# A change to a kernel

A Trainium2 kernel in Tile for eight cores. Each change is traced through the code before it is run; then its result is given, and at the end why.

## The inputs

From the reference program:

~~~python
D_MODEL = 1024
BATCH = 1
SEQ = 2048
DEPTH = 1
CHUNK = 64
WINDOW = 128
WINDOW_CHUNKS = WINDOW // CHUNK
N_Q_HEADS = 8
N_KV_HEADS = 2
Q_PER_KV = N_Q_HEADS // N_KV_HEADS
HEAD_DIM = 64
ATTN_WIDTH = N_Q_HEADS * HEAD_DIM
KV_WIDTH = N_KV_HEADS * HEAD_DIM
SSM_WIDTH = D_MODEL // 2
SSM_GROUP = 16
SSM_GROUPS = SSM_WIDTH // SSM_GROUP
SSM_STATE = 64
DT_MIN = 1e-3
DT_MAX = 1e-1
N_BRANCHES = 2
IN_WIDTH = ATTN_WIDTH + 2 * KV_WIDTH + SSM_WIDTH + N_BRANCHES * D_MODEL
D_FF = 2816
CONV_WIDTH = 3
REL_BUCKETS = 32
REL_MAX_DIST = 128
RMS_EPS = 1e-6
NEG_INF = -1e30
kernel_name = "hybrid_swa_sink_s5_convffn_block"
~~~

The reference program's inputs, by name, type and shape, before any split over the cores:

~~~text
x: bfloat16 [1, 2048, 1024]
w_in: bfloat16 [1, 1024, 3328]
attn_sinks: bfloat16 [1, 8]
w_attn_branch: bfloat16 [1, 512, 1024]
lam_re: bfloat16 [1, 32, 64]
lam_im: bfloat16 [1, 32, 64]
log_dt: bfloat16 [1, 32]
ssm_b_re: bfloat16 [1, 32, 64, 16]
ssm_b_im: bfloat16 [1, 32, 64, 16]
ssm_c_re: bfloat16 [1, 32, 16, 64]
ssm_c_im: bfloat16 [1, 32, 16, 64]
ssm_d: bfloat16 [1, 512]
w_glu: bfloat16 [1, 512, 512]
b_glu: bfloat16 [1, 512]
w_ssm_branch: bfloat16 [1, 512, 1024]
w_out: bfloat16 [1, 1024, 1024]
rel_bias: bfloat16 [32, 8]
norm_mix: bfloat16 [1, 1024]
norm_ffn: bfloat16 [1, 1024]
w_up: bfloat16 [1, 1024, 5632]
conv_w: bfloat16 [1, 3, 5632]
conv_b: bfloat16 [1, 5632]
w_down: bfloat16 [1, 2816, 1024]
norm_final: bfloat16 [1024]
~~~

## The kernel

This version passes the check below. Parts that the changes do not touch are left out, as marked.

~~~python
import math
import ml_dtypes
import numpy as np
import concourse.bass as bass
from concourse import mybir
from concourse import replica_groups as rgp
from concourse.libnrt import CoreAddress
ALL = ("core_a", "core_b", "hbm")
BF = mybir.dt.bfloat16
F32 = mybir.dt.float32
ALU = mybir.AluOpType
ACT = mybir.ActivationFunctionType
AX = mybir.AxisListType
ET = mybir.EngineType
D = 1024
KT = 8
TOK = 256
DFF = 2816
FT = 22
EPS = 1e-6
NEG = -1e30
T = 8
NCH = 256
GROUP = [list(range(8))]
def input_shard_spec():
    return {
        "x": (None, ALL, None),
        "lam_re": (None, ALL, None),
        "lam_im": (None, ALL, None),
        "log_dt": (None, ALL),
        "ssm_b_re": (None, ALL, None, None),
        "ssm_b_im": (None, ALL, None, None),
        "ssm_c_re": (None, ALL, None, None),
        "ssm_c_im": (None, ALL, None, None),
        "ssm_d": (None, ALL),
    }
def _t5_bucket(rel):
    nb, max_exact = 16, 8
    bucket = (rel > 0).astype(np.int32) * nb
    n = np.abs(rel)
    large = max_exact + (
        np.log(np.maximum(n, 1) / max_exact) / np.log(128 / max_exact) * (nb - max_exact)
    ).astype(np.int32)
    large = np.minimum(large, nb - 1)
    return bucket + np.where(n < max_exact, n, large)
def _bc(ap, axis, n):
    a = ap.unsqueeze(axis)
    shape = list(a.shape)
    shape[axis] = n
    return a.broadcast_to(shape)
def kernel(tc, ins, outs):
    nc = tc.nc
    out = outs[0]
    A = {k: ins[k][tuple(slice(None) for _ in ins[k].shape)] for k in ins}
# ... lines 55 to 68 left out
    bias_dram = nc.dram_tensor("bias_scratch", [64, 8, 320], BF)
    from contextlib import ExitStack
    with ExitStack() as es:
# ... lines 72 to 78 left out
        def sb(name, shape, dt=F32):
            return cp.tile(shape, dt, name=name)
        def mb(name, shape, dt=F32):
            return mp.tile(shape, dt, name=name)
        def pst(shape, dt=F32, name="pt"):
            return ps.tile(shape, dt, name=name, tag="ps")
        def wk(shape, dt=F32, tag="wk", bufs=2):
            return cur[0].tile(shape, dt, name=tag, tag=tag, bufs=bufs)
        man = es.enter_context(ExitStack())
        man.enter_context(tc.manual_schedule(engines={ET.PE, ET.DVE, ET.Activation, ET.SP, ET.Pool}))
        NP = 9
# ... lines 90 to 99 left out
        nc.scalar.dma_start(out=ident, in_=ident_t[:, :])
        nc.sync.dma_start(out=x_sb[:, 0, :], in_=xv[:, 0, :])
        nc.sync.dma_start(out=x_sb[:, 1, :], in_=xv[:, 1, :])
        nc.scalar.dma_start(out=vec_n[:], in_=A["norm_mix"].rearrange("o (k p) -> (o k) p", p=128))
        ldv = A["log_dt"][0:1, :].rearrange("o (a b) -> o b a", b=2)
# ... lines 105 to 138 left out
        def wchunk(view, pool=None, **kw):
            w = (pool or wp).tile([128, 2048], BF, name="w", **(kw or dict(tag="w")))
            k = view.shape[1]
            nc.sync.dma_start(out=w[:].rearrange("p (k n) -> p k n", k=k), in_=view)
            return w[:].rearrange("p (k n) -> p k n", k=k)
        win_v = A["w_in"][0].rearrange("(k p) n -> p k n", p=128)
        def win_chunk(c):
            return wchunk(win_v[:, :, c * 256 : (c + 1) * 256])
# ... lines 147 to 149 left out
        w_u = [win_chunk(3)]
        nc.sync.dma_start(out=lam_re[:], in_=A["lam_re"][0].rearrange("(a b) p -> (b p) a", b=2))
        nc.sync.dma_start(out=lam_im[:], in_=A["lam_im"][0].rearrange("(a b) p -> (b p) a", b=2))
        w_u.append(win_chunk(4))
        w_q0 = wchunk(win_v[:, 0:4, 0:512])
        nc.sync.dma_start(out=br[:], in_=A["ssm_b_re"][0].rearrange("(a b) p c -> (b p) a c", b=2))
        nc.sync.dma_start(out=bi[:], in_=A["ssm_b_im"][0].rearrange("(a b) p c -> (b p) a c", b=2))
        c2 = mb("c2", [64, 2, 2, 64], BF)
        for j, nm in enumerate(("ssm_c_re", "ssm_c_im")):
            v = A[nm][0].rearrange("g c p -> (g c) p")
            for dup in range(2):
                nc.sync.dma_start(out=c2[:, j, dup, :], in_=v)
        w_q = [w_q0, wchunk(win_v[:, 4:8, 0:512])]
        w_g = [win_chunk(5)]
        dsk = mb("dsk", [64, 1], BF)
        nc.sync.dma_start(out=dsk[:], in_=A["ssm_d"].rearrange("o c -> c o"))
        w_g.append(win_chunk(6))
        sink_b = mb("sink_b", [128, 8], BF)
        nc.sync.dma_start(out=sink_b[:], in_=A["attn_sinks"][0:1, :].broadcast_to([128, 8]))
        nc.sync.dma_start(out=vec_m[0:8, :], in_=A["norm_ffn"].rearrange("o (k p) -> (o k) p", p=128))
        nc.sync.dma_start(out=vec_m[8:12, :], in_=A["b_glu"].rearrange("o (k p) -> (o k) p", p=128))
        cv_n = sb("cv_n", [44, 4, 128], BF)
        nc.sync.dma_start(out=cv_n[:, 0:3, :], in_=A["conv_w"][0].rearrange("j (k p) -> k j p", p=128))
        nc.sync.dma_start(out=cv_n[:, 3, :], in_=A["conv_b"].rearrange("o (k p) -> (o k) p", p=128))
        def rstd_of(ss, ss_b, name):
            r = sb(name, [128, 1])
            dve.tensor_scalar(r[:], ss, ss_b, D * EPS, ALU.add, ALU.add)
            pool_e.tensor_tensor(r[:], r[:], mhalf[:], ALU.pow)
            return r
        wz = pst([128, 512])
        def pe_warm(n):
            for _ in range(n):
                pe.matmul(wz[:], zz[:, 0:128], zz[:], start=True, stop=True)
# ... lines 183 to 202 left out
        TWO_PI = 6.283185
        MAGIC = 12582912.0
# ... lines 205 to 207 left out
        xg = wk([128, KT * TOK], F32, "xg", 1)[:].rearrange("p (k t) -> p k t", k=KT)
        def x_hi(eng, k):
            src = xps[k // 4][:, k % 4, :]
            if eng is act:
                act.activation(xh[:, k, :], src, ACT.Copy, scale=gmix[:, k : k + 1])
            else:
                dve.tensor_scalar(xh[:, k, :], src, gmix[:, k : k + 1], None, ALU.mult)
        for k in range(4, 8):
# ... lines 216 to 228 left out
        KO = (4, 0, 5, 1, 6, 2, 7, 3)
        K4 = (4, 5, 6, 7, 0, 1, 2, 3)
        def k_mm(lo, ks, first, last):
            for k in ks:
                pe.matmul(k_ps[:], w_kv[:, k, 0:128], (xh, xl)[lo][:, k, :], start=first == (lo, k), stop=last == (lo, k))
        k_mm(0, KO[:5], (0, 4), None)
        for t in range(2):
# ... lines 236 to 246 left out
        def x_g(k):
            act.activation(xg[:, k, :], xps[k // 4][:, k % 4, :], ACT.Copy, scale=gmix[:, k : k + 1])
        def x_lo(k):
            pool_e.tensor_tensor(xl[:, k, :], xg[:, k, :], xh[:, k, :], ALU.subtract)
        def h_t(eng, k):
            eng.tensor_tensor(hT[:, k, :], xg[:, k, :], rrow[:], ALU.mult)
        for k in K4:
            x_g(k)
# ... lines 255 to 265 left out
        def u_mm(c):
            ups.extend(pst([128, TOK]) for _ in range(2))
            for k in (KO, K4)[c]:
                for m in (2 * c, 2 * c + 1):
                    pe.matmul(
                        ups[m][:], w_u[c][:, k, (m % 2) * 128 : (m % 2) * 128 + 128], (xh, hT)[c][:, k, :],
                        start=k == 4, stop=k == 3,
                    )
        def u_out(m):
            for hf in range(2):
                H = slice(64 * hf, 64 * hf + 64)
                src = ups[m][H, :].rearrange("p (c j s) -> p s j c", j=4, s=2)
                rsc = rrow[H, :].rearrange("p (c j s) -> p s j c", j=4, s=2)
                for s_ in range(2):
                    dst = u_send[64 * (1 - s_) : 64 * (1 - s_) + 64, 2 * m + hf]
                    if m < 2:
                        dve.tensor_tensor(dst, src[:, s_], rsc[:, s_], ALU.mult)
                    else:
                        act.activation(dst, src[:, s_], ACT.Copy)
        u_mm(0)
        bp = pst([8, 320])
# ... lines 287 to 347 left out
        ES, EC = rot[:, 0], rot[:, 1]
        tick = mb("tick", [1, 16], BF)
        nc.sync.dma_start(out=tick[:, 0:8], in_=u_send[0:1, 7, 3, 0:8])
        k_recv = mb("k_recv", [128, 8, 128], BF)
        v_recv = mb("v_recv", [64, 8, 128], BF)
        coll = ExitStack()
        cc = coll.enter_context(
            tc.collective(replica_groups=GROUP, shared_outs=[u_recv[:], k_recv[:], v_recv[:]], sems=2)
        )
        s_u, s_kv = cc.sems
        inc_u = cc.remote_dma_broadcast_einops(
            u_recv[:].rearrange("p r s c -> p r (s c)"),
            u_send.rearrange("p r s c -> p r (s c)"),
# ... lines 361 to 379 left out
        for ri in range(2):
            ctp = pst([128, 64], BF)
            pe.transpose(ctp[:], c2[:, ri].rearrange("p a b -> p (a b)"), ident[0:64, 0:64])
            for b in range(2):
                P = slice(64 * b, 64 * b + 64)
# ... lines 385 to 388 left out
        def q_mm(m):
            p = pst([128, TOK])
            for j in range(2 * KT):
                k = j % KT
                src = (xh, xl)[j // KT]
                lw = w_qp[:, k, m].rearrange("p kv d -> p (kv d)")
                pe.matmul(p[:], lw, src[:, k, :], start=j == 0, stop=j == 2 * KT - 1)
            return p
        def q_out(m, p):
            qf = wk([128, TOK], F32, "qf", 4)
            dve.scalar_tensor_tensor(qf[:], p[:], 0.125, rrow[:], ALU.mult, ALU.mult)
            act.activation(qT[:, 0, m, :], qf[:], ACT.Copy)
            return qf
        def q_lo(m, qf):
            pool_e.tensor_tensor(qT[:, 1, m, :], qf[:], qT[:, 0, m, :], ALU.subtract)
# ... lines 404 to 409 left out
        def att_mm(t):
            lg = [pst([128, 4, 128]) for _ in range(2)]
            lgs[t] = lg
            for m in range(4):
                for n, (qi, ki) in enumerate(((0, 0), (1, 0), (0, 1))):
                    for c in range(2):
                        for kv in range(2):
                            R = slice(64 * kv, 64 * kv + 64)
# ... lines 418 to 422 left out
        def att_max(t):
            ls = wk([128, KT * TOK], F32, "xg", 1)[:, 0:1024] if t == 0 else wk([128, 1024], F32, "ls1", 1)[:]
            ls = ls.rearrange("p (h k) -> p h k", h=8)
            lg = lgs[t]
# ... lines 427 to 437 left out
        def att_exp(t, hs):
            pb, ls = pbs[t]
            for h_ in hs:
                act.activation(
                    pb[:, h_, :], ls[:, h_, :], ACT.Exp, bias=mx[:, t, h_ : h_ + 1],
                    accum_out=sm[:, t, h_ : h_ + 1],
                )
            if 7 in hs:
                act.activation(esk[:, t, :], esk[:, t, :], ACT.Exp)
        def att_norm(t):
            pb = pbs[t][0]
            dve.tensor_tensor(sm[:, t, :], sm[:, t, :], esk[:, t, :], ALU.add)
            dve.tensor_scalar(sm[:, t, :], sm[:, t, :], 0.5, None, ALU.mult)
            dve.reciprocal(sm[:, t, :], sm[:, t, :])
            for h_ in range(8):
                dve.tensor_scalar(pb[:, h_, :], pb[:, h_, :], sm[:, t, h_ : h_ + 1], None, ALU.mult)
        def att_tr(t):
            pb = pbs[t][0]
            p1 = pst([128, 8, 128], BF)
            for h_ in range(8):
                pe.transpose(p1[:, h_, :], pb[:, h_, :], ident)
            pt1 = wk([128, 8, 128], BF, "pt1", 2)
            dve.tensor_copy(pt1[:], p1[:])
            return pt1
        def att_out(t, pt1):
            o = pst([128, 4, 128])
            for kv in range(2):
                C = slice(64 * kv, 64 * kv + 64)
                for c in range(2):
                    for m in range(4):
                        pe.matmul(
                            o[C, m, 64 * c : 64 * c + 64], v_sb[:, 2 * t + c, C],
                            pt1[:, 4 * kv + m, 64 * c : 64 * c + 64], start=True, stop=True,
                        )
            dve.tensor_copy(attnT[:, :, t * 128 : (t + 1) * 128], o[:])
        gates = mb("gates", [128, 16, TOK], BF)
        def gate(m):
            p = pst([128, TOK])
            w = w_g[m // 2]
            for k in range(KT):
                pe.matmul(p[:], w[:, k, (m % 2) * 128 : (m % 2) * 128 + 128], hT[:, k, :], start=k == 0, stop=k == KT - 1)
            act.activation(gates[:, m, :], p[:], ACT.Tanh, scale=0.5)
# ... lines 480 to 500 left out
        def fill():
            if fills:
                fills.pop(0)()
# ... lines 504 to 549 left out
        qps = [q_mm(m) for m in range(3)]
        inc_kv = cc.remote_dma_broadcast_einops(
            k_recv[:], k_send[:].rearrange("p a b -> p (a b)"), remote_sem=s_kv, repeat="R p f -> S p R f"
        )
        inc_kv += cc.remote_dma_broadcast_einops(
            v_recv[:], v_send[:], remote_sem=s_kv, repeat="R p f -> S p R f"
        )
        nc.sync.dma_start(out=tick[:, 8:16], in_=k_send[0:1, 1, 0:8])
        w_g += [win_chunk(8 + i) for i in range(-1, 5)]
        def rows_chunks(name, n_rows):
            v = A[name][0].rearrange("(k p) n -> p k n", p=128)
            return [wchunk(v[:, 2 * i : 2 * i + 2, :]) for i in range(n_rows // 256)]
        wab_v = A["w_attn_branch"][0].rearrange("(kv m d) n -> kv d m n", kv=2, d=64)
        w_ab = []
        for i in range(2):
            w = wp.tile([128, 2048], BF, name="w", tag="w")
            wv = w[:].rearrange("p (k n) -> p k n", k=2)
            for kv in range(2):
                nc.sync.dma_start(out=wv[64 * kv : 64 * kv + 64], in_=wab_v[kv][:, 2 * i : 2 * i + 2, :])
            w_ab.append(wv)
        w_glu = wchunk(A["w_glu"][0].rearrange("(k p) n -> p k n", p=128))
# ... lines 571 to 573 left out
        pool_e.tensor_scalar(npi[:], pw[:, 1], -1.0, None, ALU.mult)
        cc.wait_inc(s_u, inc_u, acquire=[u_recv[:]])
        cc.wait_inc(s_kv, inc_kv, acquire=[k_recv[:], v_recv[:]])
        coll.close()
        bb = mb("bb", [128, 2, 2, 16])
# ... lines 579 to 587 left out
        def gx_mid():
            qfs.append(q_out(0, qps[0]))
        def cprod(eng, o, pre, pim, vre, vim, write, tag, mid=None):
            for ri, (a0, b0, a1, b1) in enumerate(((pre, vre, pim, vim), (pre, vim, pim, vre))):
                if ri == 1 and mid:
                    mid()
                q0 = wk(o, F32, tag + "0", 1)
                q1 = wk(o, F32, tag + "1", 1)
                for a in range(2):
                    eng.tensor_tensor(q0[:, a], a0[a], b0[a], ALU.mult)
                    eng.tensor_tensor(q1[:, a], a1[a], b1[a], ALU.mult)
                for a in range(2):
                    for b in range(2):
                        P = slice(64 * b, 64 * b + 64)
                        dst = write(ri, a, b)
                        if ri == 0:
                            eng.tensor_tensor(dst, q0[P, a], q1[P, a], ALU.subtract)
                        else:
                            eng.tensor_tensor(dst, q0[P, a], q1[P, a], ALU.add)
        cprod(
            dve,
# ... lines 609 to 620 left out
        for ri in range(2):
            for a in range(2):
# ... lines 623 to 625 left out
                if ri == 0:
                    dve.tensor_copy(wst[:, ri, a], tp[:])
                else:
                    act.activation(wst[:, ri, a], tp[:], ACT.Copy)
        hmask = mb("hmask", [64, 1])
# ... lines 631 to 639 left out
        def q_mid():
            for m in range(3):
                q_lo(m, qfs[m])
# ... lines 643 to 720 left out
        dve.scalar_tensor_tensor(lall[0:64, 1, :], ident[0:64, 0:64], dskf[:], lp[:, 0:64], ALU.mult, ALU.add)
        dve.scalar_tensor_tensor(lall[64:128, 0, :], ident[0:64, 0:64], dskf[:], lp[:, 0:64], ALU.mult, ALU.add)
        dve.tensor_tensor(tmp[:], gr[:], EC, ALU.mult)
        dve.tensor_tensor(tmp2[:], gi[:], ES, ALU.mult)
        dve.tensor_tensor(hst[:, 0, :, 1:], tmp[:], tmp2[:], ALU.subtract)
        dve.tensor_tensor(hst[:, 1, :, 1:], wr[:], wi[:], ALU.add)
        att_norm(0)
        y_send = wk([128, 1024], BF, "xsend", 1)[:].rearrange("p (r c t) -> p r c t", r=8, c=32)
        y_recv = mb("y_recv", [128, 8, 32, 4], BF)
        ysv = y_send.rearrange("p r c t -> p (r c) t")
        for tau in range(4):
            p = pst([128, NCH])
            for j in range(tau + 1):
                d_ = tau - j
                pe.matmul(
                    p[:], lall[:, 2 * d_ : 2 * d_ + 2, :].rearrange("p l c -> p (l c)"), u_recv[:, :, j, :],
                    start=j == 0, stop=False,
                )
            for a in range(2):
                for ri in range(2):
                    pe.matmul(
                        p[:],
                        ca[:, ri, a, 2 * tau + 1 : 2 * tau + 3, :].rearrange("p l c -> p (l c)"),
                        hst[:, ri, a, 0:NCH],
                        start=False,
                        stop=a == 1 and ri == 1,
                    )
            act.activation(ysv[:, :, tau], p[:], ACT.Gelu_apprx_tanh)
        with tc.collective(replica_groups=GROUP, shared_outs=[y_recv[:]], sems=1) as cc:
            (s,) = cc.sems
            inc = cc.remote_dma_broadcast_einops(
                y_recv[:].rearrange("p r c t -> p r (c t)"),
                y_send.rearrange("p r c t -> p r (c t)"),
                remote_sem=s, rearrange="R p S f -> S p R f",
            )
            pt_0 = att_tr(0)
            att_norm(1)
            gate(12)
            att_out(0, pt_0)
            gate(13)
            pt_1 = att_tr(1)
            gate(14)
            att_out(1, pt_1)
            gate(15)
            cc.wait_inc(s, inc, acquire=[y_recv[:]])
        m1 = mb("m1", [128, 8, TOK], BF)
        def ab(m):
            p = pst([128, TOK])
            for k in range(4):
                pe.matmul(p[:], w_ab[k // 2][:, k % 2, m * 128 : (m + 1) * 128], attnT[:, k, :], start=k == 0, stop=k == 3)
            dve.scalar_tensor_tensor(m1[:, m, :], gates[:, m, :], 1.0, p[:], ALU.add, ALU.mult)
        for m in range(4):
            ab(m)
        y2 = mb("y2", [128, 4, TOK], BF)
        yrv = y_recv[:].rearrange("p (a b) c t -> p b a (c t)", b=2)
        y2v = y2[:].rearrange("p a (f q) -> p q a f", q=2)
        for b in range(2):
            for q in range(2):
                o, i = y2v[64 * b : 64 * b + 64, q], yrv[64 * q : 64 * q + 64, b]
                if b == 0:
                    dve.tensor_copy(o, i)
                else:
                    act.activation(o, i, ACT.Copy)
        ab(4)
        ab(5)
        yb = mb("yb", [128, 4, TOK], BF)
        for m in range(4):
            p = pst([128, TOK])
            for k in range(4):
                pe.matmul(p[:], w_glu[:, k, m * 128 : (m + 1) * 128], y2[:, k, :], start=k == 0, stop=k == 3)
            tg = wk([128, TOK], BF, "tg", 2)
            act.activation(tg[:], p[:], ACT.Tanh, scale=0.5, bias=bgh[:, m : m + 1])
            dve.scalar_tensor_tensor(yb[:, m, :], tg[:], 1.0, y2[:, m, :], ALU.add, ALU.mult)
        ab(6)
        ab(7)
        mixT = wk([128, KT, TOK], BF, "a4", 1)
        for m in range(8):
            p = pst([128, TOK])
            for k in range(4):
                pe.matmul(p[:], w_sb[k // 2][:, k % 2, m * 128 : (m + 1) * 128], yb[:, k, :], start=k == 0, stop=k == 3)
            m2 = wk([128, TOK], BF, "m2", 2)
            dve.scalar_tensor_tensor(m2[:], gates[:, 8 + m, :], 1.0, p[:], ALU.add, ALU.mult)
            dve.tensor_tensor(mixT[:, m, :], m1[:, m, :], m2[:], ALU.add)
        x2 = sb("x2", [128, 2, D])
        h2T = sb("h2T", [128, KT, TOK + 2], BF)
        hal_s = sb("hal_s", [16, D], BF)
        h2s = {}
        ss2 = mb("ss2", [128, 4])
        dve.memset(ss2[:], 0.0)
        def out_mm(t, hf, p=None, ks=range(KT)):
            S = slice(hf * 512, (hf + 1) * 512)
            if p is None:
                p = pst([128, 512])
            for k in ks:
                pe.matmul(
                    p[:], mixT[:, k, t * 128 : (t + 1) * 128], w_o[k // 2][:, k % 2, S],
                    start=k == 0, stop=k == KT - 1,
                )
            return p
        def out_x2(t, hf, p):
            S = slice(hf * 512, (hf + 1) * 512)
            dve.scalar_tensor_tensor(x2[:, t, S], p[:], 0.25, x_sb[:, t, S], ALU.mult, ALU.add)
            jn = wk([128, D], BF, f"junk{t}", 1)
            act.activation(jn[:, 0:512], x2[:, t, S], ACT.Square, accum_out=ss2[:, 2 * t + hf : 2 * t + hf + 1])
        def out_norm(t):
            r = rstd_of(ss2[:, 2 * t : 2 * t + 1], ss2[:, 2 * t + 1 : 2 * t + 2], f"rs2{t}")
            h2 = wk([128, D], BF, "h", 2)
            h2s[t] = h2
            act.activation(h2[:, 512:], x2[:, t, 512:], ACT.Copy, scale=r[:])
            dve.tensor_scalar(h2[:, 0:512], x2[:, t, 0:512], r[:], None, ALU.mult)
        def h2_tr(t):
            for hf in range(2):
                tp = pst([128, 4, 128], BF)
                for k in range(4):
                    kk_ = 4 * hf + k
                    pe.transpose(tp[:, k, :], h2s[t][:, kk_ * 128 : (kk_ + 1) * 128], ident)
                c = slice(2 + t * 128, 2 + (t + 1) * 128)
                if hf == 0:
                    for k in (0, 2):
                        dve.tensor_tensor(h2T[:, k : k + 2, c], tp[:, k : k + 2, :], _bc(vecs[:, k : k + 2], 2, 128), ALU.mult)
                else:
                    for k in range(4):
                        act.activation(h2T[:, 4 + k, c], tp[:, k, :], ACT.Copy, scale=vecs[:, 4 + k : 5 + k])
        for hf in range(2):
            out_x2(1, hf, out_mm(1, hf))
        out_norm(1)
        with tc.collective(replica_groups=GROUP, shared_outs=[hal_s[:]], sems=1) as cc:
            (s,) = cc.sems
            inc = cc.remote_dma_broadcast_einops(
                hal_s[:], h2s[1][126:128, :], remote_sem=s, repeat="R p f -> S (R p) f"
            )
            op = [out_mm(0, 0), out_mm(0, 1, ks=range(5))]
            out_x2(0, 0, op[0])
            h2_tr(1)
            out_mm(0, 1, op[1], range(5, KT))
            out_x2(0, 1, op[1])
            out_norm(0)
            cc.wait_inc(s, inc, acquire=[hal_s[:]])
        mixer.close()
        fp = es.enter_context(tc.sbuf_pool(name="fp", bufs=1, reuse_waits="tile"))
        cur[0] = es.enter_context(tc.sbuf_pool(name="fk", bufs=2, reuse_waits="tile"))
        wup_v = A["w_up"][0].rearrange("(k p) n -> p k n", p=128)
        wdn_v = A["w_down"][0].rearrange("(k p) n -> p k n", p=128)
        nfin = fp.tile([128, D], BF, name="nfin")
        w_up, w_dn = [], []
        for c in range(11):
            wv = wchunk(wup_v[:, :, c * 256 : (c + 1) * 256])
            wg = wchunk(wup_v[:, :, DFF + c * 256 : DFF + (c + 1) * 256])
            w_up.append((wv, wg))
            if c == 1:
                nc.sync.dma_start(out=nfin[:], in_=A["norm_final"].unsqueeze(0).broadcast_to([128, D]))
            if c > 1:
                w_dn.append(wchunk(wdn_v[:, 2 * c - 4 : 2 * c - 2, :], fp, tag=f"wd{c - 2}"))
        for c in (9, 10):
            w_dn.append(wchunk(wdn_v[:, 2 * c : 2 * c + 2, :], fp, tag=f"wd{c}"))
        gT = fp.tile([128, FT, TOK], BF, name="gT")
        def up_mm(p, i, side, c0, c1):
            w = w_up[i // 2][side]
            for k in range(KT):
                pe.matmul(
                    p[:, c0:c1], w[:, k, (i % 2) * 128 : (i % 2) * 128 + 128], h2T[:, k, c0:c1],
                    start=k == 0, stop=k == KT - 1,
                )
        ups = {}
        early = [(i // 2, i % 2) for i in range(6)]
        def early_mm(e):
            ups[e] = pst([128, TOK + 2])
            up_mm(ups[e], *e, 130, TOK + 2)
        for e in early[:5]:
            early_mm(e)
        hp_ = pst([128, KT, 2])
        for k in range(KT):
            pe.matmul(hp_[:, k, :], hal_s[:, k * 128 : (k + 1) * 128], ptab_s[0:16, 0:2], start=True, stop=True)
        dve.tensor_tensor(h2T[:, :, 0:2], hp_[:], _bc(vecs[:, 0:8], 2, 2), ALU.mult)
        h2_tr(0)
        early_mm(early[5])
        pend = []
        def flush():
            if pend:
                i, val, gt = pend.pop()
                gg = wk([128, TOK], BF, "gg", 3)
                act.activation(gg[:], gt[:], ACT.Gelu_apprx_tanh)
                pool_e.tensor_tensor(gT[:, i, :], gg[:], val[:], ALU.mult)
        o_recv = fp.tile([128, 8, D], BF, name="o_recv")
        groups = ((128, 64), (192, 32), (224, 32))
        o_h = [fp.tile([128, 8 * n], BF, name=f"o_h{g}") for g, (_, n) in enumerate(groups)]
        o_rech = [fp.tile([64, 8, D], BF, name=f"o_rech{g}") for g in range(2)]
        nf32 = fp.tile([128, D], BF, name="nf32")
        x2s, nfs, both, fold = [], {}, {}, []
        for g, (t0, n) in enumerate(groups):
            x2s.append(fp.tile([128, 8 * n], F32, name=f"x2s{g}"))
            fold += [(g, h) for h in range(128 // n)]
            if n not in nfs:
                nfs[n] = fp.tile([128, 8 * n], BF, name=f"nfs{n}")
                both[n] = fp.tile([128, 128], F32, name=f"both{n}")
                pool_e.tensor_tensor(both[n][:, 0:n], ident[:, 0:n], ident[:, n : 2 * n], ALU.add)
                for h in range(2, 128 // n):
                    pool_e.tensor_tensor(both[n][:, 0:n], both[n][:, 0:n], ident[:, h * n : h * n + n], ALU.add)
                for h in range(1, 128 // n):
                    pool_e.tensor_copy(both[n][:, h * n : h * n + n], both[n][:, 0:n])
        zero_d = [rec[:, r_, :] for rec in (o_recv, o_rech[0]) for r_ in range(1, 8)]
        zero_p = [o_rech[1][:, r_, c : c + 512] for r_ in range(1, 8) for c in (0, 512)]
        for i in range(FT):
            pp = []
            for side in range(2):
                if (i, side) in ups:
                    p = ups[(i, side)]
                    up_mm(p, i, side, 0, 130)
                else:
                    p = pst([128, TOK + 2])
                    up_mm(p, i, side, 0, TOK + 2)
                pp.append(p)
            a1, a2, a3 = [], [], []
            for side in range(2):
                f = i + side * FT
                a1.append(wk([128, TOK], F32, f"a1{side}", 3))
                act.activation(a1[side][:], pp[side][:, 2:], ACT.Identity, scale=cv[:, 2, f : f + 1], bias=cv[:, 3, f : f + 1])
            flush()
            for side in range(2):
                f = i + side * FT
                a2.append(wk([128, TOK], F32, f"a2{side}", 2))
                dve.scalar_tensor_tensor(a2[side][:], pp[side][:, 1 : TOK + 1], cv[:, 1, f : f + 1], a1[side][:], ALU.mult, ALU.add)
            for side in range(2):
                f = i + side * FT
                a3.append(wk([128, TOK], BF if side == 0 else F32, f"a3{side}", 3))
                dve.scalar_tensor_tensor(a3[side][:], pp[side][:, 0:TOK], cv[:, 0, f : f + 1], a2[side][:], ALU.mult, ALU.add)
            pend.append((i, a3[0], a3[1]))
            if i > 3 and fold:
                g, h = fold.pop(0)
                t0, n = groups[g]
                act.activation(
                    x2s[g][n * h : n * h + n, :], x2[t0 - 128 : t0 - 128 + n, 1, 8 * n * h : 8 * n * (h + 1)], ACT.Copy
                )
            if i == 16:
                pool_e.tensor_scalar(nf32[:], nfin[:], 32.0, None, ALU.mult)
                for n in nfs:
                    for h in range(128 // n):
                        pool_e.tensor_copy(nfs[n][n * h : n * h + n, :], nf32[n * h : n * h + n, 8 * n * h : 8 * n * (h + 1)])
            if i > 1 and zero_d:
                dve.memset(zero_d.pop(0), 0.0)
                pool_e.memset(zero_p.pop(0), 0.0)
        flush()
        ov = out[0].rearrange("(r t p) d -> t p r d", t=2, p=128)[0]
        og = [out[0].rearrange("(r q) f -> q r f", q=TOK)[t0 : t0 + n] for t0, n in groups]
        coll = ExitStack()
        recs = [o_recv[:], o_rech[0][:], o_rech[1][0:32], o_rech[1][32:64]]
        cc = coll.enter_context(tc.collective(replica_groups=GROUP, shared_outs=recs, sems=8))
        batches = (((1, 3), (3, 8)), ((1, 3), (3, 8)), ((1, 8),), ((1, 3), (3, 6), (6, 8)))
        sem_of = {}
        for n, bs in enumerate(batches):
            for b in bs:
                for r_ in range(*b):
                    sem_of[n, r_] = cc.sems[sum(len(x) for x in batches[:n]) + bs.index(b)]
        def gather(n):
            rec = recs[n]
            if n == 0:
                moves = [(rec[:, 0, :], lambda r_: rec[:, r_, :])]
            else:
                m = groups[n - 1][1]
                moves = [
                    (o_h[n - 1][m * h : m * h + m, :], lambda r_, h=h: rec[:, r_, 8 * m * h : 8 * m * (h + 1)])
                    for h in range(128 // m)
                ]
            for arm in tc.SwitchCoreId([mybir.EngineType.Pool], n=128):
                rank = arm.logical % 8
                first = arm.logical - rank
                tp_ = rgp.logical_to_physical_core_id(first, 0)
                if rank == 0:
                    if n == 0:
                        cc.wait_entry_barrier(synchronizes=recs)
                    for b in batches[n]:
                        tot = sum(
                            bin(rgp.get_dma_mask_from_physical(rgp.logical_to_physical_core_id(first + r_, 0), tp_)).count("1")
                            for r_ in range(*b)
                        )
                        cc.wait_inc(sem_of[n, b[0]], tot * len(moves), acquire=[rec[:, b[0] : b[1], :]])
                else:
                    sp = rgp.logical_to_physical_core_id(arm.logical, 0)
                    to = CoreAddress.from_physical(tp_)
                    for src, dst in moves:
                        cc.remote_dma(
                            dst(rank), src, remote_sem=sem_of[n, rank], pid=to.pnc, routing_id=to.rid,
                            dma_engine_mask=rgp.get_dma_mask_from_physical(sp, tp_),
                        )
        x3 = wk([128, D], F32, "x3", 1)
        x3n = wk([128, D], F32, "x3n", 1)
        jn = wk([128, 512], BF, "jn", 1)
        ssv = sb("ssv", [128, 2])
        dve.memset(ssv[:], 0.0)
        for n in range(2):
            S = slice(n * 512, (n + 1) * 512)
            p = pst([128, 512])
            for i in range(FT):
                pe.matmul(p[:], gT[:, i, 0:128], w_dn[i // 2][:, i % 2, S], start=i == 0, stop=i == FT - 1)
            dve.tensor_tensor(x3[:, S], p[:], x2[:, 0, S], ALU.add)
            act.activation(jn[:], x3[:, S], ACT.Square, accum_out=ssv[:, n : n + 1])
            dve.tensor_tensor(x3n[:, S], x3[:, S], nf32[:, S], ALU.mult)
        r = rstd_of(ssv[:, 0:1], ssv[:, 1:2], "rs3")
        act.activation(o_recv[:, 0, 0:384], x3n[:, 0:384], ACT.Copy, scale=r[:])
        dve.tensor_scalar(o_recv[:, 0, 384:], x3n[:, 384:], r[:], None, ALU.mult)
        gather(0)
        pending = []
        sends = []
        def finish(g, y3n, ssh, pieces):
            n = groups[g][1]
            rsum = pst([128, 1])
            for j in range(pieces):
                pe.matmul(rsum[:], both[n][:], ssh[:, j : j + 1], start=j == 0, stop=j == pieces - 1)
            r = sb(f"rsh{g}", [128, 1])
            dve.tensor_scalar(r[:], rsum[:], D * EPS, None, ALU.add)
            pool_e.tensor_tensor(r[:], r[:], mhalf[:], ALU.pow)
            act.activation(o_h[g][:, 0 : 3 * n], y3n[:, 0 : 3 * n], ACT.Copy, scale=r[:])
            dve.tensor_scalar(o_h[g][:, 3 * n :], y3n[:, 3 * n : 8 * n], r[:], None, ALU.mult)
            gather(1 + g)
        for g, (t0, n) in enumerate(groups):
            w = 8 * n
            pieces = ((0, w),) if g < 2 else ((0, 192), (192, 256))
            y3 = wk([128, 512], F32, "y3", 2)
            y3n = wk([128, 512], F32, "y3n", 2)
            ssh = sb(f"ssh{g}", [128, 2])
            dve.memset(ssh[:], 0.0)
            for j, (c0, c1) in enumerate(pieces):
                p = pst([128, c1 - c0])
                for i in range(FT):
                    if g > 0 and j == 0 and i == (11, 16, 20)[g]:
                        finish(*pending)
                    for h in range(128 // n):
                        pe.matmul(
                            p[n * h : n * h + n, :], gT[:, i, t0 : t0 + n],
                            w_dn[i // 2][:, i % 2, w * h + c0 : w * h + c1], start=i == 0, stop=i == FT - 1,
                        )
                S = slice(c0, c1)
                dve.tensor_tensor(y3[:, S], p[:], x2s[g][:, S], ALU.add)
                act.activation(jn[:, S], y3[:, S], ACT.Square, accum_out=ssh[:, j : j + 1])
                dve.tensor_tensor(y3n[:, S], y3[:, S], nfs[n][:, S], ALU.mult)
            pending = (g, y3n, ssh, len(pieces))
        finish(*pending)
        coll.close()
        for n, bs in enumerate(batches):
            for a, b in bs:
                if n == 0:
                    a = 0 if a == 1 else a
                    nc.sync.dma_start(out=ov[:, a:b, :], in_=o_recv[:, a:b, :])
                else:
                    if a == 1:
                        m = groups[n - 1][1]
                        for h in range(128 // m):
                            eng = nc.scalar if n == 3 else nc.sync
                            eng.dma_start(out=og[n - 1][:, 0, 8 * m * h : 8 * m * (h + 1)], in_=o_h[n - 1][m * h : m * h + m, :])
                    nc.sync.dma_start(out=og[n - 1][:, a:b, :], in_=recs[n][:, a:b, :])
~~~

## The check

Each version is built for the chip and then run in the instruction-level simulator with its race detector on. The run must end, and the outputs must be finite and agree with the reference within bounds. A version can fail by a data race, a semaphore race, a deadlock, NaN or inf, wrong values, a read of memory that it has not written, or a refusal by the build. The simulator fills memory that was never written with NaN and refuses most reads of bytes that still belong to an earlier tile. Tile gives a tile its slot at its first write; tiles of one tag take their slots in the order in which the code first writes them, while other ready work may be reordered; a deadlock over slots is found when the kernel is built. The race detector takes semaphore waits and drains, with what follows from them, as order. Queue order serves between TensorE's matmuls and transposes, except in the row-tile case below; on another engine it does not order a compute instruction's write after an earlier compute instruction's read, whatever the distance. It also counts as data races, when nothing orders them, two engines on one PSUM bank and 32-partition quadrant, reads included; two matmuls from different row tiles of one tiling mode into one bank and quadrant; and two Pool instructions in which different Q7 cores both read or both write the same 16 partitions, the cores being counted from each operand's start partition. A wait on an engine's compute instruction covers its earlier compute instructions. Most reads of SBUF or PSUM bytes last written under another tensor's name are refused, padding included.

## Change 1, to the kernel above

~~~diff
--- before.py
+++ after.py
@@ -918,8 +918,8 @@
                     pool_e.tensor_tensor(both[n][:, 0:n], both[n][:, 0:n], ident[:, h * n : h * n + n], ALU.add)
                 for h in range(1, 128 // n):
                     pool_e.tensor_copy(both[n][:, h * n : h * n + n], both[n][:, 0:n])
-        zero_d = [rec[:, r_, :] for rec in (o_recv, o_rech[0]) for r_ in range(1, 8)]
-        zero_p = [o_rech[1][:, r_, c : c + 512] for r_ in range(1, 8) for c in (0, 512)]
+        zero_d = [rec[:, r_, :] for rec in (o_recv, o_rech[0]) for r_ in range(rec is o_recv, 8)]
+        zero_p = [o_rech[1][:, r_, c : c + 512] for r_ in range(8) for c in (0, 512)]
         for i in range(FT):
             pp = []
             for side in range(2):
@@ -958,6 +958,7 @@
                         pool_e.tensor_copy(nfs[n][n * h : n * h + n, :], nf32[n * h : n * h + n, 8 * n * h : 8 * n * (h + 1)])
             if i > 1 and zero_d:
                 dve.memset(zero_d.pop(0), 0.0)
+            if i > 1 and zero_p:
                 pool_e.memset(zero_p.pop(0), 0.0)
         flush()
         ov = out[0].rearrange("(r t p) d -> t p r d", t=2, p=128)[0]
@@ -965,7 +966,7 @@
         coll = ExitStack()
         recs = [o_recv[:], o_rech[0][:], o_rech[1][0:32], o_rech[1][32:64]]
         cc = coll.enter_context(tc.collective(replica_groups=GROUP, shared_outs=recs, sems=8))
-        batches = (((1, 3), (3, 8)), ((1, 3), (3, 8)), ((1, 8),), ((1, 3), (3, 6), (6, 8)))
+        batches = (((1, 3), (3, 8)), ((0, 3), (3, 8)), ((0, 8),), ((0, 3), (3, 6), (6, 8)))
         sem_of = {}
         for n, bs in enumerate(batches):
             for b in bs:
@@ -985,16 +986,9 @@
                 rank = arm.logical % 8
                 first = arm.logical - rank
                 tp_ = rgp.logical_to_physical_core_id(first, 0)
-                if rank == 0:
-                    if n == 0:
-                        cc.wait_entry_barrier(synchronizes=recs)
-                    for b in batches[n]:
-                        tot = sum(
-                            bin(rgp.get_dma_mask_from_physical(rgp.logical_to_physical_core_id(first + r_, 0), tp_)).count("1")
-                            for r_ in range(*b)
-                        )
-                        cc.wait_inc(sem_of[n, b[0]], tot * len(moves), acquire=[rec[:, b[0] : b[1], :]])
-                else:
+                if rank == 0 and n == 0:
+                    cc.wait_entry_barrier(synchronizes=recs)
+                if rank > 0 or n > 0:
                     sp = rgp.logical_to_physical_core_id(arm.logical, 0)
                     to = CoreAddress.from_physical(tp_)
                     for src, dst in moves:
@@ -1002,6 +996,13 @@
                             dst(rank), src, remote_sem=sem_of[n, rank], pid=to.pnc, routing_id=to.rid,
                             dma_engine_mask=rgp.get_dma_mask_from_physical(sp, tp_),
                         )
+                if rank == 0:
+                    for b in batches[n]:
+                        tot = sum(
+                            bin(rgp.get_dma_mask_from_physical(rgp.logical_to_physical_core_id(first + r_, 0), tp_)).count("1")
+                            for r_ in range(*b)
+                        )
+                        cc.wait_inc(sem_of[n, b[0]], tot * len(moves), acquire=[rec[:, b[0] : b[1], :]])
         x3 = wk([128, D], F32, "x3", 1)
         x3n = wk([128, D], F32, "x3n", 1)
         jn = wk([128, 512], BF, "jn", 1)
@@ -1034,7 +1035,7 @@
             gather(1 + g)
         for g, (t0, n) in enumerate(groups):
             w = 8 * n
-            pieces = ((0, w),) if g < 2 else ((0, 192), (192, 256))
+            pieces = ((0, w),)
             y3 = wk([128, 512], F32, "y3", 2)
             y3n = wk([128, 512], F32, "y3n", 2)
             ssh = sb(f"ssh{g}", [128, 2])
@@ -1058,13 +1059,7 @@
         coll.close()
         for n, bs in enumerate(batches):
             for a, b in bs:
-                if n == 0:
-                    a = 0 if a == 1 else a
-                    nc.sync.dma_start(out=ov[:, a:b, :], in_=o_recv[:, a:b, :])
-                else:
-                    if a == 1:
-                        m = groups[n - 1][1]
-                        for h in range(128 // m):
-                            eng = nc.scalar if n == 3 else nc.sync
-                            eng.dma_start(out=og[n - 1][:, 0, 8 * m * h : 8 * m * (h + 1)], in_=o_h[n - 1][m * h : m * h + m, :])
-                    nc.sync.dma_start(out=og[n - 1][:, a:b, :], in_=recs[n][:, a:b, :])
+                if n == 0 and a == 1:
+                    nc.sync.dma_start(out=ov[:, 0, :], in_=o_recv[:, 0, :])
+                dst = ov if n == 0 else og[n - 1]
+                nc.sync.dma_start(out=dst[:, a:b, :], in_=recs[n][:, a:b, :])
~~~

### Trace

1. The hunks in order.
- zero_d and zero_p: slot 0 of `o_rech[0]` and of `o_rech[1]` joins the memset lists.
- Loop over FT: the Pool memset gets its own guard `if i > 1 and zero_p`.
- batches: for n = 1, 2, 3 the first batch starts at rank 0. This changes `sem_of` and the waited totals.
- gather: rank 0 now issues `cc.remote_dma` for n > 0 to its own core, into `rec[:, 0, ...]`. Its waits move behind those sends.
- pieces: group 2 computes in one piece of 256 columns instead of 192 + 64. This touches the PSUM tag "ps", `ssh`, `jn` and `rsum`.
- Final stores: slot 0 of the groups now comes from `recs[n]` instead of `o_h`, and o_recv slot 0 gets a store of its own.

2. Zero lists. `range(rec is o_recv, 8)` is range(True, 8), which gives 1..7 for o_recv, and range(False, 8), which gives 0..7 for `o_rech[0]`. zero_d has 7 + 8 = 15 entries. zero_p has 8 × 2 = 16 entries of [64, 512]. Trips i = 2..21 number 20. zero_d is popped at i = 2..16 and zero_p at i = 2..17, so both empty. The old single guard would have stopped zero_p at 15 pops, but the new guard `if i > 1 and zero_p` pops the sixteenth, slot 7 columns 512..1023, at i = 17. Every byte of `o_rech` is written on every core. The memset operands are SBUF bf16, legal on both engines. The two engines write different tiles.

3. Pool neighbours. At i = 16 and 17 the memset stands next to the `nfs` copies and the `flush` multiply. It writes `o_rech[1]` from partition 0 over 64 partitions, and no neighbour touches that tile. The Trainium skill (GPSIMD reference) warns that Q7 cores do not wait for each other between instructions. Here each memset covers its own columns, and in every one of these memsets core k writes partitions 16k..16k+15, so no cross-core overlap arises between the memsets.

4. Semaphore allocation. Batch counts are 2, 2, 1, 3, total 8, equal to `sems=8`. For n = 1 the offset is 2: ranks 0..2 get sems[2], ranks 3..7 get sems[3]. For n = 2 ranks 0..7 get sems[4]. For n = 3: ranks 0..2 sems[5], 3..5 sems[6], 6..7 sems[7]. For n = 0 key (0, 0) does not exist. Is it looked up? The send guard `rank > 0 or n > 0` excludes it, and the wait uses b[0] = 1 or 3. No KeyError.

5. Totals. Each sender raises the semaphore by its mask's bit count per move. For n = 1 the wait at b = (0, 3) expects the sum over r_ = 0, 1, 2 of the counts, times 2 moves. Rank 0 now sends 2 moves with `get_dma_mask_from_physical(sp, tp_)`, where sp equals tp_. The total's r_ = 0 term is the same call with the same arguments, so both sides agree whatever the value. For n = 2 and 3 there are 4 moves and the factor is 4. The batches (3, 8), (3, 6) and (6, 8) leave rank 0 out. No second phase reuses a semaphore, so no wait can be met by foreign increments.

6. Could the wait precede the send on rank 0? In the new text the `for src, dst in moves` loop stands before `if rank == 0: for b in batches[n]`, both in one arm on Pool. Rank 0 queues its own moves and then waits. Peers do not wait for rank 0's gather waits. At n = 0 rank 0 passes the entry barrier, sends nothing, and waits for ranks 1..7, who send independently. Then gather(1) on rank 0 sends and waits. No cycle follows from that.

7. Is the self-addressed copy ordered after the memsets of slot 0? Those memsets precede `tc.collective(... shared_outs=recs ...)`, and `recs` covers all of both tiles. Rank 0's Pool then runs `cc.wait_entry_barrier(synchronizes=recs)` at n = 0, before the first self-send at n = 1. That line orders the DVE and Pool memsets before the new DMA writes.

8. Is the source ready and stable? `finish` writes `o_h[g]` by ACT (columns 0 to 3n) and DVE (3n to 8n) and then calls gather(1 + g), which reads it as the source on every sending rank. On rank 0 that is a new reader of an old kind of operand. Each `o_h[g]` is written once and has its own tile, so no later write meets the read.

9. Shapes. n = 1: m = 64, source `o_h[0][64h:64h+64, :]` is [64, 512], destination `rec[:, 0, 512h:512h+512]` is [64, 512]. n = 2 and 3: m = 32, source [32, 256], destination a [32, 256] slice at columns 256h, h = 0..3, ending at 1024. `recs[3]` starts at partition 32 of `o_rech[1]`, apart from `recs[2]`. Slot 0 is fully covered.

10. Is a core legal as its own remote target? The address comes from `CoreAddress.from_physical(tp_)`. The broadcasts with `repeat="R p f -> S p R f"` fill all eight slots, the own one included, which shows own-core delivery there. The mask for an identical pair is computed by an unseen library function, and the Trainium skill does not say what it returns. An empty mask would be the risk. Nothing printed points to that.

11. Group 2 in one piece. `p = pst([128, 256])` is 1 KiB per partition, within one bank. For h = 0..3 the outputs lie in partitions 32h..32h+31, each its own quadrant. Does a `start` on one h clear another's bits? The Trainium skill (PSUM) gives the zero region as bank × written quadrants, so the groups are independent. Right operand columns are 256h..256h+255. `x2s[2]`, `nfs[32]` and `y3[:, 0:256]` all have 256 columns. `ssh[:, 0:1]` gets the full sum. `finish` gets pieces = 1, so the matmul has start and stop both true, and column 1 stays unused. `finish(*pending)` for group 1 fires once, at i = 20, j = 0. One fewer PSUM tile is asked for.

12. Rotation: y3 and y3n have 2 bufs. Group 2 takes group 0's slot. Group 0's y3n was last read by the finish issued in group 1 at i = 16, earlier in the code. No slot cycle.

13. Final stores. For n = 0 slot 0 goes out alone, then 1:3 and 3:8. For n = 1 rows 0:3 and 3:8, for n = 2 0:8, for n = 3 0:3, 3:6, 6:8. `og[n - 1]` is [n rows, 8, 1024], matching `recs[n]`. All 2048 rows are stored once. On rank 0 each read of a received slot follows an acquire: `acquire=[rec[:, b[0] : b[1], :]]` now includes slot 0 for n = 1, 2 and 3. On other ranks slot 0 of the groups holds the memset zeros. Their slots 1..7 were zeros already, so their outputs were never the full result, and the check must rest on rank 0's.

14. Weighing. No fault found. The riskiest new access is rank 0's own-core DMA into `rec[:, 0, ...]`. It is ordered after the memsets by `wait_entry_barrier(synchronizes=recs)` and before the stores by `cc.wait_inc` with slot 0 in the acquire. The leftover doubt is the own-pair DMA mask. The version is expected to pass.

Verdict before the run: it passes the check (chance of passing: 82 in 100).

### Result

The version passed the check.

## Why change 1 passed

A near version read memory that it had not written, or went out of bounds:

~~~text
concourse.bass_interp.WorkerFailure: Worker process crashed during simulation: 2 (exit code 1), 3 (exit code 1), 4 (exit code 1), 5 (exit code 1), 6 (exit code 1)
Worker 2 raised RuntimeError: Attempt to read data for sbuf tensor o_rech0_1589 (id: 215) accessed memory that's potentially conflicting with
- m1_1191 (line 82, id: 148)
(The other workers' errors are in this exception's `raised`, and on stderr.)
~~~

From that version to this one:

~~~diff
--- before.py
+++ after.py
@@ -919,6 +919,6 @@
                 for h in range(1, 128 // n):
                     pool_e.tensor_copy(both[n][:, h * n : h * n + n], both[n][:, 0:n])
-        zero_d = [rec[:, r_, :] for rec in (o_recv, o_rech[0]) for r_ in range(1, 8)]
-        zero_p = [o_rech[1][:, r_, c : c + 512] for r_ in range(1, 8) for c in (0, 512)]
+        zero_d = [rec[:, r_, :] for rec in (o_recv, o_rech[0]) for r_ in range(rec is o_recv, 8)]
+        zero_p = [o_rech[1][:, r_, c : c + 512] for r_ in range(8) for c in (0, 512)]
         for i in range(FT):
             pp = []
@@ -959,4 +959,5 @@
             if i > 1 and zero_d:
                 dve.memset(zero_d.pop(0), 0.0)
+            if i > 1 and zero_p:
                 pool_e.memset(zero_p.pop(0), 0.0)
         flush()
~~~

The change makes the final stores read slot 0 of the group buffers on every core: `nc.sync.dma_start(out=dst[:, a:b, :], in_=recs[n][:, a:b, :])` with a = 0 for n = 1 and n = 2, and for n = 3 in its first batch. A sender writes the slot of its own rank, so only rank 0 sends into slot 0, and every remote move lands on rank 0's core. On the other ranks its bytes come solely from the memsets.

Here `for r_ in range(rec is o_recv, 8)` starts at 0 for `o_rech[0]`, `zero_p` covers slots 0 to 7, and `if i > 1 and zero_p:` lets its sixteenth entry run at i = 17, after zero_d's fifteen are gone. So slot 0 is written everywhere under its own name.

The near version kept `range(1, 8)` in both lists. Its workers 2 to 6 crashed, and worker 2's message names a read of `o_rech0` conflicting with `m1`. In that version slot 0 is the only part of `o_rech[0]` that ranks other than 0 never write, and the final store is its only reader there. Its bytes still belonged to the mixer tile `m1`, and the repair adds just the missing writes. The deciding rule, from the check and the message, is that most reads of bytes last written under another tensor's name are refused.

On rank 0, `wait_entry_barrier(synchronizes=recs)` stands between the memsets and the self-send, and the acquire that now includes slot 0 makes the stores wait for the count.

The trace in hindsight. The forecast was right. Step 2 decided it by counting 15 and 16 entries against 20 trips; step 13 said what slot 0 holds on other ranks.

Step 6 is false in "Rank 0 queues its own moves and then waits", in "waits for ranks 1..7" and in "gather(1) on rank 0 sends and waits": `cc.wait_inc` here has no `block_collective=True`, so it executes nothing on Pool itself and makes later accesses of the acquired slots wait. Its conclusion of no cycle stands.

The pass settles step 10's doubt for the simulator: rank 0's copy to itself is accepted and delivers the right values. Nothing was run on a chip.

To carry over. When a final store on all cores starts reading a slot that only one core receives, check that every other core writes that slot under its own name first, and that a shared guard does not cut off the longer of two lists of memsets.
